# A change to a kernel

A Trainium2 kernel in Tile for eight cores. Each change is traced through the code before it is run; then its result is given, and at the end why.

## The inputs

From the reference program:

~~~python
D_MODEL = 1024
BATCH = 1
SEQ = 512
DEPTH = 1
CHUNK = 64
GMLP_GROUPS = 8
GMLP_GROUP_DIM = 64
GMLP_WIDTH = GMLP_GROUPS * GMLP_GROUP_DIM
GMLP_BLOCK = 128
DIFF_HEADS = 8
DIFF_QK_DIM = 64
DIFF_V_DIM = 2 * DIFF_QK_DIM
DIFF_QK_WIDTH = DIFF_HEADS * 2 * DIFF_QK_DIM
DIFF_WIDTH = DIFF_HEADS * DIFF_V_DIM
Q_BLOCK = 128
N_GROUPS = 4
EXPERTS_PER_GROUP = 8
N_EXPERTS = N_GROUPS * EXPERTS_PER_GROUP
EXPERT_TOPK = 2
EXPERT_HIDDEN = 512
DISPATCH_BLOCK = 256
ALPHA = (2.0 * DEPTH) ** 0.25
BETA = (8.0 * DEPTH) ** -0.25
LN_EPS = 1e-5
RMS_EPS = 1e-5
OFF_U = 0
OFF_V = OFF_U + GMLP_WIDTH
OFF_Q = OFF_V + GMLP_WIDTH
OFF_K = OFF_Q + DIFF_QK_WIDTH
OFF_VAL = OFF_K + DIFF_QK_WIDTH
OFF_GA = OFF_VAL + DIFF_WIDTH
OFF_GB = OFF_GA + D_MODEL
IN_WIDTH = OFF_GB + D_MODEL
kernel_name = 'hybrid_gmlp_diffattn_hmoe_deepnorm'
~~~

The reference program's inputs, by name, type and shape, before any split over the cores:

~~~text
x: bfloat16 [1, 512, 1024]
w_in: bfloat16 [1, 1024, 6144]
b_in: bfloat16 [1, 6144]
sg_ln_g: bfloat16 [1, 512]
sg_ln_b: bfloat16 [1, 512]
sg_w: bfloat16 [1, 8, 128, 128]
sg_b: bfloat16 [1, 8, 128]
w_branch_a: bfloat16 [1, 512, 1024]
lam_q1: bfloat16 [1, 64]
lam_k1: bfloat16 [1, 64]
lam_q2: bfloat16 [1, 64]
lam_k2: bfloat16 [1, 64]
subln_g: bfloat16 [1, 128]
w_branch_b: bfloat16 [1, 1024, 1024]
w_out: bfloat16 [1, 1024, 1024]
ln1_g: bfloat16 [1, 1024]
ln1_b: bfloat16 [1, 1024]
w_group: bfloat16 [1, 1024, 4]
b_group: bfloat16 [1, 4]
w_expert: bfloat16 [1, 1024, 32]
b_expert: bfloat16 [1, 32]
w_gate: bfloat16 [1, 32, 1024, 512]
w_up: bfloat16 [1, 32, 1024, 512]
w_down: bfloat16 [1, 32, 512, 1024]
ln2_g: bfloat16 [1, 1024]
ln2_b: bfloat16 [1, 1024]
~~~

## The kernel

This version passes the check below. Parts that the changes do not touch are left out, as marked.

~~~python
import math
from contextlib import ExitStack, nullcontext
import numpy as np
import concourse.bass as bass
import concourse.tile as tile
from concourse import mybir
from concourse.libnrt import (
    TRN2_NUM_CORES_PER_NODE,
    PhysicalAddress,
    get_dma_mask_from_physical,
    logical_to_physical_core_id,
)
BF = mybir.dt.bfloat16
F32 = mybir.dt.float32
AF = mybir.ActivationFunctionType
OP = mybir.AluOpType
AX = mybir.AxisListType
GROUPS = [list(range(8))]
ALPHA = 2.0 ** 0.25
ALL8 = ("core_a", "core_b", "hbm")
CAP = 64
ROWS = 32
PARTS = [(n, hf) for n in range(2) for hf in range(2)]
ARMS = 4 * TRN2_NUM_CORES_PER_NODE
# ... lines 25 to 37 left out
def _split(v):
    import ml_dtypes
    hi = float(np.float32(v).astype(ml_dtypes.bfloat16))
    return hi, float(np.float32(v - hi).astype(ml_dtypes.bfloat16))
def _consts():
    p = np.arange(128)
    slopes = np.zeros((8, 128), np.float32)
    alibi = np.zeros((8, 2, 512), np.float32)
    kk = np.arange(512)
    for h in range(8):
        slope = 2.0 ** -(h + 1)
        slopes[h] = slope
        alibi[h, 0] = slope * 64 * (kk // 64)
        alibi[h, 1] = slope * (kk % 64)
    return slopes, alibi
def kernel(tc, ins, outs):
# ... lines 54 to 63 left out
    ) as ps:
        def gbank(name):
            return ps.tile([128, 512], F32, name=name, tag="g", bufs=6)
        def tbank(name):
            return ps.tile([128, 1024], BF, name=name, tag="tp", bufs=2)
        ident = sb.tile([128, 128], BF, name="ident")
        xt = sb.tile([128, 4, 1024], BF, name="xt", tag="sA")
# ... lines 71 to 73 left out
        ones = sb.tile([128, 128], BF, name="ones")
# ... lines 75 to 80 left out
        actw = sb.tile([128, 2], F32, name="actw")
        nc.scalar.activation(actw[:, 0:1], ones[:, 0:1], AF.Gelu)
        pid = nc.sync.partition_id()
        apid = nc.scalar.partition_id()
        gpid = nc.gpsimd.partition_id()
        tpid = nc.tensor.partition_id()
        wgt = sb.tile([128, 8, 256], BF, name="wgt", tag="sD")
        wqk = sb.tile([128, 8, 2, 128], BF, name="wqk", tag="sE")
        wvv = sb.tile([128, 8, 192], BF, name="wvv", tag="sF")
        wu = sb.tile([128, 8, 64], BF, name="wu", tag="sG")
        win = w_in[0].rearrange("(k p) c -> p k c", p=128)
        win_qk = w_in[0][:, 1024:3072].rearrange("(k p) (j c) -> p k j c", p=128, j=2)
        nc.sync.dma_start(out=wvv[:, :, 128:192], in_=win[:, :, bass.ds(512 + pid * 64, 64)])
        nc.sync.dma_start(out=wvv[:, :, 0:128], in_=win[:, :, bass.ds(3072 + pid * 128, 128)])
        nc.sync.dma_start(out=wu[:], in_=win[:, :, bass.ds(pid * 64, 64)])
        for j in range(2):
            nc.sync.dma_start(out=wqk[:, :, j, :], in_=win_qk[:, :, j, bass.ds(pid * 128, 128)])
        nc.sync.dma_start(out=wgt[:], in_=win[:, :, bass.ds(4096 + pid * 256, 256)])
        brow = sb.tile([1, 768], BF, name="brow")
        b2 = b_in[:, :]
        nc.scalar.dma_start(out=brow[:, 0:256], in_=b2[:, bass.ds(4096 + apid * 256, 256)])
        b3 = b2[:, 1024:4096].rearrange("a (j c) -> a j c", j=3)
        nc.scalar.dma_start(
            out=brow[:, 256:640].rearrange("a (j c) -> a j c", j=3), in_=b3[:, :, bass.ds(apid * 128, 128)]
        )
        nc.scalar.dma_start(out=brow[:, 640:704], in_=b2[:, bass.ds(512 + apid * 64, 64)])
        nc.scalar.dma_start(out=brow[:, 704:768], in_=b2[:, bass.ds(apid * 64, 64)])
        rows = sb.tile([1, 704], BF, name="rows")
        roff = {}
# ... lines 110 to 117 left out
        ):
            w = ap.shape[1]
            if n in ("sg_b", "b_group", "b_expert"):
                late.append((rows[:, off : off + w], ap))
# ... lines 122 to 125 left out
        def row(a, b=None):
            return rows[:, roff[a][0] : roff[b or a][1]]
        qT = [sb.tile([66, 512], BF, name=f"qT{c}") for c in range(2)]
        kT = [sb.tile([66, 512], BF, name=f"kT{c}") for c in range(2)]
        for c in range(2):
            nc.gpsimd.memset(qT[c][64:66, :], 1.0)
            nc.gpsimd.dma_start(out=kT[c][64:66, :], in_=alibi_d[bass.ds(gpid, 1), :, :].rearrange("a p c -> (a p) c"))
        upper = sb.tile([128, 128], BF, name="upper")[:]
        nc.gpsimd.affine_select(
            out=upper, in_=ones, pattern=[[1, 128]], compare_op=OP.is_gt, fill=0.0, base=0, channel_multiplier=-1
        )
        iota1 = sb.tile([128, 64], BF, name="iota1")[:]
        nc.gpsimd.iota(
            iota1, pattern=[[1, 64]], base=1, channel_multiplier=0, allow_small_or_imprecise_dtypes=True
        )
        same = sb.tile([128, 8, 16], BF, name="same")
        nc.gpsimd.affine_select(
            out=same[:], in_=ones.rearrange("p (a c) -> p a c", a=8), pattern=[[-16, 8], [0, 16]],
            compare_op=OP.is_ge, fill=0.0, base=0, channel_multiplier=1,
        )
        nc.gpsimd.affine_select(
            out=same[:], in_=same[:], pattern=[[16, 8], [0, 16]],
            compare_op=OP.is_ge, fill=0.0, base=15, channel_multiplier=-1,
        )
        samef = same[:].rearrange("p a c -> p (a c)")
        above = sb.tile([128, 128], BF, name="above")
        nc.gpsimd.tensor_tensor(out=above[:], in0=samef, in1=upper, op=OP.mult)
        twos = sb.tile([64, 128], BF, name="twos")
        nc.gpsimd.memset(twos[:], float(CAP // ROWS))
        sel2 = sb.tile([2, 2, 64], BF, name="sel2")
        nc.gpsimd.affine_select(
            out=sel2[:], in_=ones[0:2, :].rearrange("p (a c) -> p a c", a=2), pattern=[[-1, 2], [0, 64]],
            compare_op=OP.is_equal, fill=0.0, base=0, channel_multiplier=1,
        )
        sel2 = sel2[:].rearrange("p a c -> p (a c)")
        fold = sb.tile([128, 112], BF, name="fold")
        nc.gpsimd.tensor_tensor(out=fold[:, 0:64], in0=ident[:, 0:64], in1=ident[:, 64:128], op=OP.add)
        nc.gpsimd.tensor_tensor(out=fold[:, 64:96], in0=fold[:, 0:32], in1=fold[:, 32:64], op=OP.add)
        nc.gpsimd.tensor_tensor(out=fold[:, 96:112], in0=fold[:, 64:80], in1=fold[:, 80:96], op=OP.add)
        selq = sb.tile([128, 4, 64], BF, name="selq")
        nc.gpsimd.memset(selq[:], 0.0)
        for q in range(4):
            nc.gpsimd.tensor_copy(out=selq[:, q, q * 16 : q * 16 + 16], in_=fold[:, 96:112])
        for out, in_ in late:
            nc.gpsimd.dma_start(out=out, in_=in_)
        sgw = sb.tile([128, 128], BF, name="sgw")
        nc.sync.dma_start(out=sgw[:], in_=ins["sg_w"][0, 0])
        slope = sb.tile([128, 1], F32, name="slope")
        nc.sync.dma_start(out=slope[:], in_=slope_d[bass.ds(pid, 1), :].rearrange("a p -> p a"))
        wa = sb.tile([128, 4, 128], BF, name="wa")
        wb = sb.tile([128, 8, 1024], BF, name="wb", tag="sH")
        wo = sb.tile([128, 8, 1024], BF, name="wo", tag="sI")
        lnr = sb.tile([2, 4, 512], BF, name="lnr", tag="sL")
        wr = sb.tile([128, 8, 36], BF, name="wr")
        halfm = sb.tile([128, 128], F32, name="halfmt")
        DEPTH = 6
        queue = []
        def load(out, in_, size=1, depth=DEPTH):
            with tc.issue_after(queue[-1].ins) if queue else nullcontext():
                d = nc.sync.dma_start(out=out, in_=in_)
            if len(queue) >= depth:
                tc.add_manual_dep(d.ins, queue[-depth].ins.name, dep, reason="order")
            queue.extend([d] * size)
        LN = ("ln1_g", "ln1_b", "ln2_g", "ln2_b")
        load(out=wa[:], in_=ins["w_branch_a"][0].rearrange("(p k) c -> p k c", k=4))
        wgr = sb.tile([128, 2, 4, 4], BF, name="wgr")
        wer = sb.tile([128, 2, 4, 32], BF, name="wer")
        small = [(lnr[:, j, :], ins[n][0].rearrange("(h c) -> h c", h=2)) for j, n in enumerate(LN)]
        small += [
            (t[:], ins[n][0].rearrange("(h p c) e -> p h c e", h=2, c=4))
            for t, n in ((wgr, "w_group"), (wer, "w_expert"))
        ]
        for t, n in ((wb, "w_branch_b"), (wo, "w_out")):
            half = ins[n][0].rearrange("(k p) c -> p k c", p=128)
            for q in range(4):
                c = slice(q * 256, q * 256 + 256)
                load(out=t[:, bass.ds(pid % 2 * 4, 4), c], in_=half[:, :, c], size=2, depth=7)
        wg_t = [sb.tile([128, 8, 512], BF, name=f"wg{e}") for e in range(4)]
        wu_t = [sb.tile([128, 8, 512], BF, name=f"wu{e}") for e in range(2)]
        wd_t = [sb.tile([128, 4, 1024], BF, name=f"wd{e}") for e in range(2)]
        def load_k(t, n, e, ks=range(8)):
            for k in ks:
                load(out=t[:, k, :], in_=ins[n][0, e, k * 128 : k * 128 + 128, :])
        PIECES = ((0, 512), (512, 256), (768, 256))
        def load_n(t, e, n):
            off, width = PIECES[n]
            c = slice(off, off + width)
            v = ins["w_down"][0, e].rearrange("(k p) c -> p k c", p=128)
            step = 512 // width
            for k in range(0, 4, step):
                load(out=t[:, k : k + step, c], in_=v[:, k : k + step, c])
        for e in range(2):
            load_k(wg_t[e], "w_gate", e)
            load_k(wu_t[e], "w_up", e)
        load_k(wg_t[2], "w_gate", 2, range(6))
        sta = sb.tile([128, 8, 8], F32, name="sta")
        tgr = sb.tile([128, 8, 2, 64], BF, name="tgr")
        sgr = sb.tile([128, 4, 512], BF, name="sgr")
        yar = sb.tile([128, 8, 64], BF, name="yar")
        otr = sb.tile([128, 8, 64], BF, name="otr")
        stack = ExitStack()
        cc = stack.enter_context(
            tc.collective(replica_groups=GROUPS, shared_outs=[sta[:], tgr[:], sgr[:], otr[:], yar[:], wb[:], wo[:]], sems=7)
        )
        mhalf = sb.tile([128, 4], F32, name="mhalf")
        nc.vector.memset(mhalf[:], -0.5)
        epsr = sb.tile([1, 2, 2], F32, name="epsr")
        nc.vector.memset(epsr[:], 0.0)
        nc.vector.memset(epsr[:, 0, 1:2], 4e-5)
        nc.vector.memset(epsr[:, 1, 1:2], 1e-5)
        lam_init = 0.8 - 0.6 * math.exp(0.0)
        def warm(n, data, gate=None):
            bank = gbank("warm")
            for j in range(n):
                mm = nc.tensor.matmul(bank[:, 0 : data.shape[1]], ones, data, start=True, stop=True)
                if j == 0 and gate is not None:
                    tc.add_manual_dep(mm.ins, gate.ins.name, dep, reason="order")
        warm(22, ones)
        xT = sb.tile([128, 8, 512], BF, name="xT", tag="sB")
        for i in range(4):
            tp = tbank(f"xtp{i}")
            for k in range(8):
                xp_ins = nc.tensor.transpose(tp[:, k * 128 : k * 128 + 128], xt[:, i, k * 128 : k * 128 + 128], ident)
            tpv = tp[:].rearrange("p (k t) -> p k t", k=8)
            x_ins = nc.vector.tensor_copy(out=xT[:, 0:4, i * 128 : i * 128 + 128], in_=tpv[:, 0:4, :])
            nc.scalar.copy(out=xT[:, 4:8, i * 128 : i * 128 + 128], in_=tpv[:, 4:8, :])
        val = sb.tile([128, 4, 128], BF, name="val")
        vg = sb.tile([128, 4, 64], F32, name="vg")
        def vals(i2):
            g = gbank(f"vv{i2}")
            for i in (2 * i2, 2 * i2 + 1):
                dst = g[:, (i % 2) * 192 : (i % 2) * 192 + 192]
                for k in range(8):
                    nc.tensor.matmul(
                        dst, xT[:, k, i * 128 : i * 128 + 128], wvv[:, k, :], start=k == 0, stop=False
                    )
                nc.tensor.matmul(dst, ones[0:1, :], brow[:, 512:704], start=False, stop=True)
            gv = g[:, 0:384].rearrange("p (i c) -> p i c", i=2)
            nc.scalar.activation(vg[:, 2 * i2 : 2 * i2 + 2, :], gv[:, :, 128:192], AF.Gelu)
            nc.vector.tensor_copy(out=val[:, 2 * i2 : 2 * i2 + 2, :], in_=gv[:, :, 0:128])
# ... lines 266 to 272 left out
        bcol = sb.tile([128, 5], F32, name="bcol")
        nc.vector.tensor_copy(out=bcol[:, 0:4], in_=bcp[:, 0:4])
        nc.vector.tensor_copy(out=bcol[0:64, 4:5], in_=bcp[0:64, 4:5])
        bsc = sb.tile([128, 4], F32, name="bsc")
# ... lines 277 to 281 left out
        uT = sb.tile([64, 512], BF, name="uT")
# ... lines 283 to 286 left out
        lng = sb.tile([128, 2, 64], F32, name="lng")
        nc.scalar.copy(out=lng[:].rearrange("p a c -> p (a c)"), in_=mis[:, 128:256])
        st = sb.tile([128, 2, 4], F32, name="st")
        vsq = sb.tile([128, 4, 64], F32, name="vsq", tag="sM")
# ... lines 291 to 294 left out
        idl = sb.tile([128, 2, 128], BF, name="idl")
        xsel = sb.tile([128, 2, 192], BF, name="xsel")
        hsum = sb.tile([128, 64], F32, name="hsum")
        diffm = sb.tile([128, 128], F32, name="diffm")
        st_ins = nc.vector.tensor_reduce(out=st[:, 1, :], in_=vsq[:], axis=AX.X, op=OP.add)
        inc = cc.remote_dma_broadcast_einops(
            sta[:], st[:].rearrange("p a b -> p (a b)"), remote_sem=cc.sems[0], repeat="R p f -> S p R f"
        )
        dist = sb.tile([128, 128], F32, name="dist")
        diag = sb.tile([128, 128], BF, name="diag")
        ident_s = sb.tile([128, 128], BF, name="idents")
        with tc.issue_after(nc.cur_bb.bb.instructions[-1]):
# ... lines 307 to 313 left out
            nc.gpsimd.tensor_scalar(out=ident_s[:], in0=ident, scalar1=slope[:], scalar2=None, op0=OP.mult)
        cc.wait_inc(cc.sems[0], inc, acquire=[sta[:]])
        lp = sb.tile([1, 2, 64], F32, name="lp")
        lv = row("lam_q1", "lam_k2").rearrange("a (x y c) -> a x y c", x=2, y=2)
        with tc.issue_after(st_ins.ins):
            nc.vector.tensor_tensor(out=lp[:], in0=lv[:, :, 0, :], in1=lv[:, :, 1, :], op=OP.mult)
        le = sb.tile([1, 4], F32, name="le")
# ... lines 321 to 323 left out
        lr = sb.tile([1, 1], F32, name="lr")
        onef = sb.tile([1, 128], F32, name="onef")
        nc.vector.memset(onef[:], 1.0)
        sm = sb.tile([128, 8], F32, name="sm")
        nc.vector.tensor_reduce(out=sm[:], in_=sta[:].rearrange("p r f -> p f r"), axis=AX.X, op=OP.add)
        mu = sb.tile([128, 4], F32, name="mu")
        nc.vector.tensor_scalar(out=mu[:], in0=sm[:, 0:4], scalar1=1.0 / 512, scalar2=None, op0=OP.mult)
        mu2 = sb.tile([128, 4], F32, name="mu2")
        nc.vector.tensor_tensor(out=mu2[:], in0=mu[:], in1=mu[:], op=OP.mult)
        vr = sb.tile([128, 4], F32, name="vr")
# ... lines 334 to 336 left out
        rs = sb.tile([128, 4], F32, name="rs")
        nc.vector.tensor_scalar(out=vr[:], in0=vr[:], scalar1=1e-5, scalar2=None, op0=OP.add)
        nc.gpsimd.tensor_tensor(out=rs[:], in0=vr[:], in1=mhalf[:, 0:4], op=OP.pow)
        vn = sb.tile([128, 4, 64], F32, name="vn", tag="sN")
# ... lines 341 to 345 left out
        for j in range(2):
# ... lines 347 to 349 left out
            for c in range(2):
                pc = slice(c * 64, c * 64 + 64)
                if j == 0:
                    nc.scalar.activation(qT[c][0:64, :], g[pc, :], AF.Identity, bias=bsc[pc, 2:3], scale=0.125)
# ... lines 354 to 360 left out
        with tc.issue_after(k_ins.ins):
            nc.vector.scalar_tensor_tensor(
                out=lr[:], in0=le[:, 3:4], scalar=-lam_init, in1=le[:, 2:3], op0=OP.add, op1=OP.subtract
            )
        swp = tbank("swp")
        swT = sb.tile([128, 128], BF, name="swT")
        with tc.issue_after(qk_ins.ins):
            nc.tensor.transpose(swp[:, 0:128], sgw[:], ident)
        with tc.issue_after(k_ins.ins):
            nc.vector.tensor_copy(out=swT[:], in_=swp[:, 0:128])
            nc.vector.memset(swT[64:128, 0:64], 0.0)
        mis2 = gbank("mis2")
        nc.tensor.matmul(mis2[:, 0:1], onef[:], lr[:], start=True, stop=True)
        nlam = sb.tile([128, 1], F32, name="nlam")
        with tc.issue_after(k_ins.ins):
            nc.vector.tensor_copy(out=nlam[:], in_=mis2[:, 0:1])
        subc = sb.tile([128, 1], F32, name="subc")
        nc.vector.tensor_scalar(out=subc[:], in0=mis[:, 0:1], scalar1=1.0 - lam_init, scalar2=None, op0=OP.mult)
        vn1 = sb.tile([128, 4, 64], F32, name="vn1")
        nc.gpsimd.tensor_tensor(
            out=vn1[:], in0=vn[:], in1=lng[:, 0, :].unsqueeze(1).to_broadcast([128, 4, 64]), op=OP.mult
        )
        vn2 = sb.tile([128, 4, 64], BF, name="vn2")
        v2_ins = nc.gpsimd.tensor_tensor(
            out=vn2[:], in0=vn1[:], in1=lng[:, 1, :].unsqueeze(1).to_broadcast([128, 4, 64]), op=OP.add
        )
        with tc.issue_after(v2_ins.ins):
            for arm in tc.SwitchCoreId([mybir.EngineType.Pool], n=ARMS):
                rank = arm.logical % 8
                node = arm.logical - rank
                src, dst = (
                    logical_to_physical_core_id(node + r, arm.node_id_4 & 1, trn_type="TRN2") for r in (rank, rank ^ 1)
                )
                to = PhysicalAddress.from_phys(dst)
                mine_k = slice(rank % 2 * 4, rank % 2 * 4 + 4)
                for j, t in enumerate((wb, wo)):
                    cc.remote_dma(
                        t[:, mine_k, :], t[:, mine_k, :], remote_sem=cc.sems[5 + j], pid=to.pnc, routing_id=to.rid,
                        dma_engine_mask=get_dma_mask_from_physical(src, dst),
                    )
                    cc.wait_inc(
                        cc.sems[5 + j], bin(get_dma_mask_from_physical(dst, src)).count("1"), acquire=[t[:]]
                    )
            for out, in_ in small:
                nc.gpsimd.dma_start(out=out, in_=in_)
            nc.gpsimd.tensor_tensor(out=hsum[:], in0=ident[:, 0:64], in1=ident[:, 64:128], op=OP.add)
            for j in range(2):
                nc.gpsimd.tensor_scalar(
                    out=halfm[:, j * 64 : j * 64 + 64], in0=hsum[:], scalar1=0.5, scalar2=None, op0=OP.mult
                )
            nc.gpsimd.tensor_tensor(out=diffm[:], in0=ident, in1=halfm[:], op=OP.subtract)
            for j, v in enumerate((hi, lo)):
                nc.gpsimd.tensor_scalar(out=idl[:, j, :], in0=ident, scalar1=v, scalar2=None, op0=OP.mult)
            nc.gpsimd.memset(xsel[:], 0.0)
            for j, v in enumerate((hi2, lo2)):
                nc.gpsimd.tensor_scalar(
                    out=xsel[:, j, 64:128], in0=ident[:, bass.ds((gpid % 2) * 64, 64)], scalar1=v, scalar2=None,
                    op0=OP.mult,
                )
        def scores(i):
            nk = (i + 1) * 128
            nm = sb.tile([128, 2], F32, name=f"nm{i}")
            l = sb.tile([128, 2], F32, name=f"l{i}")
            if i > 1:
                sp = [gbank(f"s{i}{c}")[:, 0:nk] for c in range(2)]
            else:
                s2 = gbank(f"s{i}")[:, 0 : 2 * nk].rearrange("p (c k) -> p c k", c=2)
                sp = [s2[:, c, :] for c in range(2)]
            for c in range(2):
                nc.tensor.matmul(sp[c], qT[c][:, i * 128 : nk], kT[c][:, 0:nk], start=True, stop=False)
                nc.tensor.matmul(sp[c][:, i * 128 : nk], ident_s[:], diag[:], start=False, stop=True)
                if i > 1:
                    nc.vector.tensor_reduce(out=nm[:, c : c + 1], in_=sp[c], axis=AX.X, op=OP.max, negate=True)
            if i < 2:
                nc.vector.tensor_reduce(out=nm[:], in_=s2, axis=AX.X, op=OP.max, negate=True)
            es = []
            for c in range(2):
                e = sb.tile([128, nk], BF, name=f"e{i}{c}")
                nc.scalar.activation(e[:], sp[c], AF.Exp, bias=nm[:, c : c + 1], accum_out=l[:, c : c + 1])
                es.append(e)
            return es, l
        def weights(i, es, l):
            nk = (i + 1) * 128
            r = sb.tile([128, 2], F32, name=f"r{i}")
            nc.vector.reciprocal(r[:], l[:])
            dg = wk.tile([128, 2, 128], BF, name="dg")
# ... lines 447 to 457 left out
            ats = wk.tile([128, 512], BF, name="ats")
# ... lines 459 to 463 left out
        oT = sb.tile([128, 512], BF, name="oT")
        r_ins = []
        def values(i, ats):
# ... lines 467 to 472 left out
            ms = sb.tile([128, 1], F32, name=f"ms{i}")
            osq = wk.tile([128, 128], F32, name="osq")
            nc.scalar.activation(osq[:], o[:, 0:128], AF.Square, scale=128.0 ** -0.5, accum_out=ms[:])
            rr = sb.tile([128, 1], F32, name=f"rr{i}")
# ... lines 477 to 479 left out
        def finish(i, o, rr, _):
            on = wk.tile([128, 128], BF, name="on")
            nc.vector.tensor_scalar(out=on[:], in0=o[:, 0:128], scalar1=rr[:], scalar2=None, op0=OP.mult)
            otp = tbank(f"otp{i}")
            t_ins = nc.tensor.transpose(otp[:, 0:128], on[:], ident)
            o_ins = nc.vector.tensor_scalar(
                out=oT[:, i * 128 : i * 128 + 128], in0=otp[:, 0:128], scalar1=subc[:], scalar2=None, op0=OP.mult
            )
            return t_ins, o_ins
        tg = sb.tile([128, 2, 512], BF, name="tg", tag="sK")
        def gates():
            for j in range(2):
                g = gbank(f"gt{j}")
                for k in range(8):
                    nc.tensor.matmul(
                        g[:], wgt[:, k, j * 128 : j * 128 + 128], xT[:, k, :], start=k == 0, stop=k == 7
                    )
                    if k == 7:
                        nc.scalar.activation(tg[:, j, :], g[:], AF.Tanh, bias=bsc[:, j : j + 1], scale=0.5)
                    yield
        gate_steps = gates()
        def gate(n):
            for _ in range(n):
                next(gate_steps, None)
# ... lines 504 to 512 left out
        for i in range(4):
            dst = gm[0:64, i * 128 : i * 128 + 128]
            nc.tensor.matmul(dst, vn2[:, i, :], swT[:], start=True, stop=False)
            nc.tensor.matmul(dst, ones[0:1, 0:64], row("sg_b"), start=False, stop=True)
        sgT = sb.tile([64, 512], BF, name="sgT")
        nc.vector.tensor_tensor(out=sgT[:], in0=uT[:], in1=gm[0:64, :], op=OP.mult)
        inc = cc.remote_dma_broadcast_einops(
            sgr[:], sgT[:], remote_sem=cc.sems[2], repeat="R (t c) f -> S (R t) c f", sizes={"c": 4}
        )
        cc.wait_inc(cc.sems[2], inc, acquire=[sgr[:]])
        gate(2)
        ov3 = values(3, at3)
        at1 = weights(1, *sc1)
        gate(2)
        def send_gates(j):
            return cc.remote_dma_broadcast_einops(
                tgr[:, :, j, :], tg[:, j, :], remote_sem=cc.sems[1], rearrange="R p (S f) -> S p R f"
            )
        ov2 = values(2, at2)
# ... lines 532 to 540 left out
        with tc.issue_after(t_ins.ins):
            ya = gbank("ya")
            for c in range(4):
                ya_mm = nc.tensor.matmul(ya[:], wa[:, c, :], sgr[:, c, :], start=c == 0, stop=c == 3)
        yas = sb.tile([128, 512], BF, name="yas")
        nc.scalar.copy(out=yas[:], in_=ya[:])
        inc = cc.remote_dma_broadcast_einops(
            yar[:], yas[:], remote_sem=cc.sems[4], rearrange="R p (S f) -> S p R f"
        )
        cc.wait_inc(cc.sems[4], inc, acquire=[yar[:]])
        with tc.issue_after(ya_mm.ins):
            finish(1, *ov1)
        last_o, o_ins = finish(0, *ov0)
        inc = cc.remote_dma_broadcast_einops(
            otr[:], oT[:], remote_sem=cc.sems[3], rearrange="R p (S f) -> S p R f"
        )
        cc.wait_inc(cc.sems[3], inc, acquire=[otr[:]])
        inc_g += send_gates(1)
        cc.wait_inc(cc.sems[1], inc_g, acquire=[tgr[:]])
        lnp = {}
        for j, n in enumerate(LN):
            g = gbank("lnb" + n)
            with tc.issue_after(last_o.ins):
                nc.tensor.matmul(g[:], sel2, lnr[:, j, :], start=True, stop=True)
            t = sb.tile([128, 512], BF, name=n + "_t")
            nc.scalar.copy(out=t[:], in_=g[:])
            lnp[n] = t
        stack.close()
        with tc.issue_after(r_ins[-1].ins):
            nc.gpsimd.tensor_copy(out=wr[:, :, 0:4], in_=wgr[:].rearrange("p h c e -> p (h c) e"))
            nc.gpsimd.tensor_copy(out=wr[:, :, 4:36], in_=wer[:].rearrange("p h c e -> p (h c) e"))
        mx = gbank("mx")
        for j in range(2):
            for hf in range(2):
                nc.tensor.matmul(
                    mx[:], xsel[:, j, 64 - hf * 64 : 192 - hf * 64],
                    xt[:, bass.ds(tpid // 2, 1), hf * 512 : hf * 512 + 512].rearrange("p a c -> p (a c)"),
                    start=j + hf == 0, stop=False, skip_group_check=True,
                )
        tgv = tgr[:].rearrange("p r j t -> p (r j t)")
        zT = sb.tile([128, 8, 64], BF, name="zT")
        z1 = sb.tile([128, 512], BF, name="z1", tag="sz0")[:]
        z2 = sb.tile([128, 512], BF, name="z2", tag="sz1")[:]
        zTf = zT[:].rearrange("p m t -> p (m t)")
        nc.vector.scalar_tensor_tensor(
            out=z1, in0=tgv[:, 0:512], scalar=1.0, in1=yar[:].rearrange("p r t -> p (r t)"), op0=OP.add, op1=OP.mult
        )
        zt_ins = None
        for hf in range(2):
            yb = gbank(f"yb{hf}")
            for m in range(4 * hf, 4 * hf + 4):
                for k in range(8):
                    nc.tensor.matmul(
                        yb[:, (m % 4) * 64 : (m % 4) * 64 + 64], wb[:, k, m * 128 : m * 128 + 128], otr[:, k, :],
                        start=k == 0, stop=k == 7,
                    )
            sl = slice(hf * 256, hf * 256 + 256)
            with tc.issue_after(zt_ins.ins) if hf else nullcontext():
                nc.vector.scalar_tensor_tensor(
                    out=z2[:, sl], in0=tgv[:, 512 + hf * 256 : 768 + hf * 256], scalar=1.0, in1=yb[:, 0:256],
                    op0=OP.add, op1=OP.mult,
                )
            zt_ins = nc.vector.tensor_tensor(out=zTf[:, sl], in0=z1[:, sl], in1=z2[:, sl], op=OP.add)
        for k in range(8):
            for hf in range(2):
                nc.tensor.matmul(
                    mx[hf * 64 : hf * 64 + 64, :], zT[:, k, :], wo[:, k, hf * 512 : hf * 512 + 512],
                    start=False, stop=k == 7, skip_group_check=True,
                )
        def layer_bank(nm, n):
            pm = gbank(nm + "pm")
            nc.tensor.matmul(pm[:, 0:2], onef[:], epsr[:, n, :], start=True, stop=False, skip_group_check=True)
            return pm
        def layer_stats(bs, nm, pm, root=False):
            mv = sb.tile([128, 2], F32, name=nm + "mv")
            nc.vector.bn_aggr(out=mv[:], in_=bs[:])
            if root:
                nc.tensor.matmul(pm[:, 0:2], halfm[:], mv[:], start=False, stop=True, skip_group_check=True)
                pmean = gbank(nm + "pmean")
                nc.tensor.matmul(pmean[:, 0:1], halfm[:], mv[:, 0:1], start=True, stop=True, skip_group_check=True)
                va = sb.tile([128, 1], F32, name=nm + "va")
                rstd = sb.tile([128, 1], F32, name=nm + "rstd")
                nc.scalar.activation(va[:], pm[:, 0:1], AF.Square, bias=mv[:, 0:1], scale=-1.0)
                nc.scalar.activation(rstd[:], pm[:, 1:2], AF.Sqrt, bias=va[:])
                return pmean, rstd
            nc.tensor.matmul(pm[:, 0:2], halfm[:], mv[:], start=False, stop=True, skip_group_check=True)
            nc.tensor.matmul(pm[:, 2:3], diffm[:], mv[:, 0:1], start=True, stop=True, skip_group_check=True)
            mm = pm
            va = sb.tile([128, 1], F32, name=nm + "va")
            nc.vector.tensor_scalar(
                out=va[:], in0=pm[:, 2:3], scalar1=pm[:, 2:3], scalar2=pm[:, 1:2], op0=OP.mult, op1=OP.add
            )
            rstd = sb.tile([128, 1], F32, name=nm + "rstd")
            nc.gpsimd.tensor_tensor(out=rstd[:], in0=va[:], in1=mhalf[:, 0:1], op=OP.pow)
            return mm, rstd
        def layer_apply(s, gam, bet, out, mean, rstd, pieces, inner=False):
            t = sb.tile([128, 512], F32, name="lnt", tag="lnt")
            w = 512 // pieces
            cols = [slice(n * w, n * w + w) for n in range(pieces)]
            def centre(c):
                return nc.vector.scalar_tensor_tensor(
                    out=t[:, c], in0=s[:, c], scalar=mean[:, 0:1], in1=gam[:, c], op0=OP.subtract, op1=OP.mult
                )
            def scale(c):
                return nc.vector.scalar_tensor_tensor(
                    out=out[:, c], in0=t[:, c], scalar=rstd[:], in1=bet[:, c], op0=OP.mult, op1=OP.add
                )
# ... lines 648 to 660 left out
        hall = sb.tile([128, 4, 1024], BF, name="hall", tag="sA")
        Er = sb.tile([128, 4, 4], F32, name="Er")
        Fr = sb.tile([128, 4, 1], F32, name="Fr")
        rec = sb.tile([128, ROWS // 16, 1024], BF, name="rec")
        mostr = sb.tile([128, 8, 1], F32, name="mostr")
        cc = stack.enter_context(
            tc.collective(replica_groups=GROUPS, shared_outs=[hall[:], Er[:], Fr[:], rec[:], mostr[:]], sems=7)
        )
        hb = sb.tile([128, 512], BF, name="hb")
        pm1 = layer_bank("l1", 0)
        bs1 = sb.tile([128, 6], F32, name="bs1")
        nc.vector.bn_stats(out=bs1[:], in_=mx[:])
        mean, rstd = layer_stats(bs1, "l1", pm1)
        layer_apply(mx, lnp["ln1_g"], lnp["ln1_b"], hb, mean, rstd, 1)
        inc = 0
        for hf in range(2):
            inc += cc.remote_dma_broadcast_einops(
                hall[:, :, hf * 512 : hf * 512 + 512], hb[hf * 64 : hf * 64 + 64, :], remote_sem=cc.sems[0],
                repeat="R (q t) f -> S (R t) q f", sizes={"q": 4},
            )
        cc.wait_inc(cc.sems[0], inc, acquire=[hall[:]])
        htp = tbank("htp")
        for c in range(4):
# ... lines 684 to 686 left out
        hT = sb.tile([128, 4, 128], BF, name="hT")
        nc.vector.tensor_copy(out=hT[:].rearrange("p c t -> p (c t)"), in_=htp[:, 0:512])
        lgp = gbank("lgp")
        for hf in range(2):
            for c in range(4):
                nc.tensor.matmul(
                    lgp[0:64, 0:36], hT[:, c, hf * 64 : hf * 64 + 64], wr[:, hf * 4 + c, :],
                    start=hf == 0 and c == 0, stop=False,
                )
        nc.tensor.matmul(lgp[0:64, 0:36], ones[0:1, 0:64], row("b_group", "b_expert"), start=False, stop=True)
        warm(6, hb[:])
        lg = lgp[0:64, 0:36]
        ngx = sb.tile([64, 1], F32, name="ngx")
        nc.vector.tensor_reduce(out=ngx[:], in_=lg[:, 0:4], axis=AX.X, op=OP.max, negate=True)
        ge = sb.tile([64, 4], F32, name="ge")
        gs = sb.tile([64, 1], F32, name="gs")
        pen = sb.tile([64, 4], F32, name="pen")
        pen_ins = nc.vector.tensor_scalar(out=pen[:], in0=lg[:, 0:4], scalar1=ngx[:], scalar2=0.0, op0=OP.add, op1=OP.is_lt)
        em = sb.tile([64, 32], F32, name="em")
# ... lines 706 to 710 left out
        tc.add_manual_dep(ge_ins.ins, em_ins.ins.name, dep, reason="order")
        nt = sb.tile([64, 1], F32, name="nt")
        nc.vector.tensor_reduce(out=nt[:], in_=em[:], axis=AX.X, op=OP.max, negate=True)
        ee = sb.tile([64, 32], F32, name="ee")
# ... lines 715 to 717 left out
        t8 = sb.tile([64, 8], F32, name="t8")
        nc.vector.max(out=t8[:], in_=em[:])
        ek = sb.tile([64, 32], F32, name="ek")
        esum = sb.tile([64, 1], F32, name="esum")
# ... lines 722 to 724 left out
        inc = cc.remote_dma_broadcast_einops(
            Er[:], ek[:], remote_sem=cc.sems[1], rearrange="R (q t) (S e) -> S (R t) q e", sizes={"q": 4}
        )
        cc.wait_inc(cc.sems[1], inc, acquire=[Er[:]])
        rinv = sb.tile([64, 1], F32, name="rinv")
        with tc.issue_after(ek_ins.ins):
            nc.vector.tensor_tensor(out=rinv[:], in0=esum[:], in1=gs[:], op=OP.mult)
            w_ins = nc.vector.reciprocal(rinv[:], rinv[:])
        inc = cc.remote_dma_broadcast_einops(
            Fr[:], rinv[:], remote_sem=cc.sems[6], repeat="R (q t) f -> S (R t) q f", sizes={"q": 4}
        )
        cc.wait_inc(cc.sems[6], inc, acquire=[Fr[:]])
        goes = sb.tile([64, 8], BF, name="goes")
        with tc.issue_after(w_ins.ins):
# ... lines 739 to 743 left out
        tc.add_manual_dep(queue[first].ins, pen_ins.ins.name, dep, reason="order")
        warm(1, hb[:], ek_ins)
        mk = sb.tile([128, 4, 4], BF, name="mk")
# ... lines 747 to 755 left out
        pos = sb.tile([128, 4, 4], BF, name="pos")
# ... lines 757 to 762 left out
        most = sb.tile([128, 1], F32, name="most")
        nc.vector.tensor_reduce(out=most[:], in_=tot[:, 0:12], axis=AX.X, op=OP.max)
        inc = cc.remote_dma_broadcast_einops(mostr[:], most[:], remote_sem=cc.sems[5], repeat="R p f -> S p R f")
        cc.wait_inc(cc.sems[5], inc, acquire=[mostr[:]])
        P01 = sb.tile([128, 16, CAP], BF, name="P01", tag="sF")
        PW = sb.tile([128, 16, CAP], BF, name="PW", tag="sG")
        posf = pos[:].rearrange("p q e -> p (q e)")
        Wr = sb.tile([128, 4, 4], F32, name="Wr")
# ... lines 771 to 778 left out
        posx = sb.tile([128, 16], F32, name="posx")
# ... lines 780 to 787 left out
        xeT = sb.tile([128, 8, 256], BF, name="xeT", tag="sD")
        for h in range(2):
# ... lines 790 to 796 left out
            for j in range(2):
                dst = xeT[:, 4 * h + 2 * j : 4 * h + 2 * j + 2, :].rearrange("p k s -> p (k s)")
                if j == 0:
                    nc.vector.tensor_copy(out=dst, in_=d[j][:])
                else:
                    nc.scalar.copy(out=dst, in_=d[j][:])
        NB = ROWS // 16
        come = sb.tile([128, 4], BF, name="come")
# ... lines 805 to 812 left out
        pc = sb.tile([128, 4], BF, name="pc")
        nc.vector.scalar_tensor_tensor(out=pc[:], in0=pu[:, 0:4], scalar=1.0, in1=come[:], op0=OP.add, op1=OP.mult)
        pg = sb.tile([64, 8], BF, name="pg")
# ... lines 816 to 818 left out
        oh = sb.tile([128, 4, ROWS], BF, name="oh")
# ... lines 820 to 823 left out
        back = sb.tile([128, 4 * NB, 8, 16], BF, name="back", tag="sL")
# ... lines 825 to 829 left out
        og = sb.tile([64, NB, 8, 16], BF, name="og", tag="sN")
# ... lines 831 to 835 left out
        PT = sb.tile([128, 2, 4, 128], BF, name="PT", tag="sK")
        PB = sb.tile([128, 2, NB, 128], BF, name="PB", tag="sM")
        mine = sb.tile([128, NB, 64], BF, name="mine")
        wu23 = sb.tile([128, 2, 8, 512], BF, name="wu23", tag="sI")
        wd23 = sb.tile([128, 2, 4, 1024], BF, name="wd23", tag="sH")
# ... lines 841 to 848 left out
        ys = sb.tile([128, 2, 1024], BF, name="ys", tag="sE")
        hhs = []
        for pr in range(2):
# ... lines 852 to 863 left out
            sl = wk.tile([128, 512], BF, name="sl")
            sl_ins = nc.scalar.activation(sl[:], gp[:], AF.Silu)
            hh = sb.tile([128, 2, 4, 64], BF, name=f"hh{pr}")
# ... lines 867 to 885 left out
        mosta = sb.tile([128, 1], F32, name="mosta")
        nc.vector.tensor_reduce(out=mosta[0:1, :], in_=mostr[0:1], axis=AX.XY, op=OP.max)
        mosti = sb.tile([128, 1], mybir.dt.int32, name="mosti")
        nc.vector.tensor_copy(out=mosti[0:1, :], in_=mosta[0:1, :])
        part = sb.tile([128, 4, 1024], BF, name="part", tag="sB")
        for n, (off, width) in enumerate(PIECES):
            cs = slice(off, off + width)
            for pr in range(2):
                yp = gbank(f"yp{pr}{n}")
                for k in range(4):
                    for a in range(2):
                        nc.tensor.matmul(
                            yp[a * 64 : a * 64 + 64, 0:width], hhs[pr][:, a, k, :], wd_t[2 * pr + a][:, k, cs],
                            start=k == 0, stop=k == 3,
                        )
                if pr == 0:
                    nc.vector.tensor_copy(out=ys[:, pr, cs], in_=yp[:, 0:width])
                else:
                    nc.scalar.copy(out=ys[:, pr, cs], in_=yp[:, 0:width])
            for q in range(NB):
                cp = gbank(f"cp{n}{q}")
                for pr in range(2):
                    nc.tensor.matmul(cp[:, 0:width], PB[:, pr, q, :], ys[:, pr, cs], start=pr == 0, stop=pr == 1)
                if q % 2 == 0:
                    nc.vector.tensor_copy(out=part[:, q, cs], in_=cp[:, 0:width])
                else:
                    nc.scalar.copy(out=part[:, q, cs], in_=cp[:, 0:width])
            inc = cc.remote_dma_broadcast_einops(
                rec[:, 0:NB, cs], part[:, 0:NB, cs], remote_sem=cc.sems[2 + n], rearrange="R (S t) q f -> S (R t) q f"
            )
            if n == 0:
                tc.add_manual_dep(nc.cur_bb.bb.instructions[-1], queue[-4].ins.name, dep, reason="order")
            cc.wait_inc(cc.sems[2 + n], inc, acquire=[rec[:, 0:NB, cs]])
        stack.close()
        fin = sb.tile([128, 2, 8, 256], BF, name="fin")
        with tc.issue_after(pw_ins.ins):
            nc.gpsimd.memset(fin[:], 0.0)
        ob = sb.tile([128, 512], BF, name="ob")
        ov = outs[0][0].rearrange("(r t) d -> t r d", t=64)
        def tail(cc, tag, pick, rows, blocks):
            acc = gbank(tag + "acc")
            pm2 = layer_bank(tag + "l2", 1)
            bs2 = sb.tile([128, 6], F32, name=tag + "bs2")
            for j in range(2):
                nc.tensor.matmul(acc[:], idl[:, j, :], hb[:], start=j == 0, stop=False, skip_group_check=True)
            for off, width in PIECES:
                hs, os_ = slice(off // 512 * 64, off // 512 * 64 + 64), slice(off % 512, off % 512 + width)
                for q in range(blocks):
                    nc.tensor.matmul(
                        acc[hs, os_], pick[:, q, :], rows[:, q, off : off + width],
                        start=False, stop=q == blocks - 1, skip_group_check=True,
                    )
# ... lines 938 to 940 left out
            for arm in tc.SwitchCoreId([mybir.EngineType.Pool, mybir.EngineType.SP, mybir.EngineType.Activation], n=ARMS):
# ... lines 942 to 945 left out
                ]
                to = PhysicalAddress.from_phys(phys[0])
                for n, hf in PARTS if rank else ():
                    pr = slice(hf * 64, hf * 64 + 64)
                    cc.remote_dma(
                        fin[pr, n, rank, :], ob[pr, n * 256 : n * 256 + 256], remote_sem=cc.sems[2 * n + hf],
                        pid=to.pnc, routing_id=to.rid,
                        dma_engine_mask=get_dma_mask_from_physical(phys[rank], phys[0]),
                    )
                if rank == 0:
                    cc.wait_entry_barrier(synchronizes=[fin[:]])
                    total = sum(bin(get_dma_mask_from_physical(p, phys[0])).count("1") for p in phys[1:])
                    for n, hf in PARTS:
                        cc.wait_inc(cc.sems[2 * n + hf], total, acquire=[fin[hf * 64 : hf * 64 + 64, n]])
                    own = ov[:, 0, :].rearrange("t (h n c) -> n h t c", h=2, n=2)
                    nc.sync.dma_start(out=own[0], in_=ob[:, 0:256])
                    nc.gpsimd.dma_start(out=own[1], in_=ob[:, 256:512])
                    for n, hf in PARTS:
                        off = hf * 512 + n * 256
                        eng = nc.sync if hf == 0 else nc.scalar
                        eng.dma_start(out=ov[:, 1:8, off : off + 256], in_=fin[hf * 64 : hf * 64 + 64, n, 1:8])
        count = nc.values_load(mosti[0:1, 0:1], min_val=0, max_val=512)
        with tc.If(count <= CAP, preferred_fallthrough_block=True) as fits:
            with tc.collective(replica_groups=GROUPS, shared_outs=[fin[:]], sems=4) as cc:
                tail(cc, "f", mine, rec, NB)
        with fits.Else():
            nc.vector.memset(part[:], 0.0)
            nc.vector.tensor_scalar(out=posx[:], in0=posx[:], scalar1=float(CAP), scalar2=None, op0=OP.add)
            with tc.For_i(0, 512 // CAP, 1):
# ... lines 975 to 997 left out
                for pr in range(2):
# ... lines 999 to 1007 left out
                    sl = wk.tile([128, 512], BF, name="sl")
# ... lines 1009 to 1017 left out
                for n in range(2):
                    cs = slice(n * 512, n * 512 + 512)
                    for pr in range(2):
                        yp = gbank(f"oy{pr}{n}")
# ... lines 1022 to 1033 left out
            rec2 = fin[:].rearrange("p a b c -> p (a b c)").rearrange("p (q c) -> p q c", q=4)
            with tc.collective(replica_groups=GROUPS, shared_outs=[rec2], sems=1) as c2:
                inc = c2.remote_dma_broadcast_einops(
                    rec2, part[:], remote_sem=c2.sems[0], rearrange="R (S t) q f -> S (R t) q f"
                )
                c2.wait_inc(c2.sems[0], inc, acquire=[rec2])
            nc.vector.tensor_copy(out=part[:], in_=rec2)
            with tc.collective(replica_groups=GROUPS, shared_outs=[fin[:]], sems=4) as cc:
                tail(cc, "o", selq, part, 4)
~~~

## The check

Each version is built for the chip and then run in the instruction-level simulator with its race detector on. The run must end, and the outputs must be finite and agree with the reference within bounds. A version can fail by a data race, a semaphore race, a deadlock, NaN or inf, wrong values, a read of memory that it has not written, or a refusal by the build. The simulator fills memory that was never written with NaN and refuses most reads of bytes that still belong to an earlier tile. Tile gives a tile its slot at its first write; tiles of one tag take their slots in the order in which the code first writes them, while other ready work may be reordered; a deadlock over slots is found when the kernel is built.

## Change 1, to the kernel above

~~~diff
--- before.py
+++ after.py
@@ -173,8 +173,17 @@
         slope = sb.tile([128, 1], F32, name="slope")
         nc.sync.dma_start(out=slope[:], in_=slope_d[bass.ds(pid, 1), :].rearrange("a p -> p a"))
         wa = sb.tile([128, 4, 128], BF, name="wa")
-        wb = sb.tile([128, 8, 1024], BF, name="wb", tag="sH")
-        wo = sb.tile([128, 8, 1024], BF, name="wo", tag="sI")
+        wb = sb.tile([128, 4, 8, 256], BF, name="wb", tag="sH")
+        wo = sb.tile([128, 2, 8, 512], BF, name="wo", tag="sI")
+        sta = sb.tile([128, 8, 8], F32, name="sta")
+        tgr = sb.tile([128, 8, 2, 64], BF, name="tgr")
+        sgr = sb.tile([128, 4, 512], BF, name="sgr")
+        yar = sb.tile([128, 8, 64], BF, name="yar")
+        otr = sb.tile([128, 8, 64], BF, name="otr")
+        stack = ExitStack()
+        cc = stack.enter_context(
+            tc.collective(replica_groups=GROUPS, shared_outs=[sta[:], tgr[:], sgr[:], otr[:], yar[:], wb[:], wo[:]], sems=7)
+        )
         lnr = sb.tile([2, 4, 512], BF, name="lnr", tag="sL")
         wr = sb.tile([128, 8, 36], BF, name="wr")
         halfm = sb.tile([128, 128], F32, name="halfmt")
@@ -197,9 +206,12 @@
         ]
         for t, n in ((wb, "w_branch_b"), (wo, "w_out")):
             half = ins[n][0].rearrange("(k p) c -> p k c", p=128)
-            for q in range(4):
-                c = slice(q * 256, q * 256 + 256)
-                load(out=t[:, bass.ds(pid % 2 * 4, 4), c], in_=half[:, :, c], size=2, depth=7)
+            parts, width = t.shape[1], t.shape[3]
+            for q in range(parts):
+                load(
+                    out=t[:, q, bass.ds(pid % 2 * 4, 4), :], in_=half[:, :, q * width : q * width + width],
+                    size=8 // parts, depth=7,
+                )
         wg_t = [sb.tile([128, 8, 512], BF, name=f"wg{e}") for e in range(4)]
         wu_t = [sb.tile([128, 8, 512], BF, name=f"wu{e}") for e in range(2)]
         wd_t = [sb.tile([128, 4, 1024], BF, name=f"wd{e}") for e in range(2)]
@@ -218,15 +230,6 @@
             load_k(wg_t[e], "w_gate", e)
             load_k(wu_t[e], "w_up", e)
         load_k(wg_t[2], "w_gate", 2, range(6))
-        sta = sb.tile([128, 8, 8], F32, name="sta")
-        tgr = sb.tile([128, 8, 2, 64], BF, name="tgr")
-        sgr = sb.tile([128, 4, 512], BF, name="sgr")
-        yar = sb.tile([128, 8, 64], BF, name="yar")
-        otr = sb.tile([128, 8, 64], BF, name="otr")
-        stack = ExitStack()
-        cc = stack.enter_context(
-            tc.collective(replica_groups=GROUPS, shared_outs=[sta[:], tgr[:], sgr[:], otr[:], yar[:], wb[:], wo[:]], sems=7)
-        )
         mhalf = sb.tile([128, 4], F32, name="mhalf")
         nc.vector.memset(mhalf[:], -0.5)
         epsr = sb.tile([1, 2, 2], F32, name="epsr")
@@ -395,7 +398,7 @@
                 mine_k = slice(rank % 2 * 4, rank % 2 * 4 + 4)
                 for j, t in enumerate((wb, wo)):
                     cc.remote_dma(
-                        t[:, mine_k, :], t[:, mine_k, :], remote_sem=cc.sems[5 + j], pid=to.pnc, routing_id=to.rid,
+                        t[:, :, mine_k, :], t[:, :, mine_k, :], remote_sem=cc.sems[5 + j], pid=to.pnc, routing_id=to.rid,
                         dma_engine_mask=get_dma_mask_from_physical(src, dst),
                     )
                     cc.wait_inc(
@@ -591,7 +594,7 @@
             for m in range(4 * hf, 4 * hf + 4):
                 for k in range(8):
                     nc.tensor.matmul(
-                        yb[:, (m % 4) * 64 : (m % 4) * 64 + 64], wb[:, k, m * 128 : m * 128 + 128], otr[:, k, :],
+                        yb[:, (m % 4) * 64 : (m % 4) * 64 + 64], wb[:, m // 2, k, m % 2 * 128 : m % 2 * 128 + 128], otr[:, k, :],
                         start=k == 0, stop=k == 7,
                     )
             sl = slice(hf * 256, hf * 256 + 256)
@@ -604,7 +607,7 @@
         for k in range(8):
             for hf in range(2):
                 nc.tensor.matmul(
-                    mx[hf * 64 : hf * 64 + 64, :], zT[:, k, :], wo[:, k, hf * 512 : hf * 512 + 512],
+                    mx[hf * 64 : hf * 64 + 64, :], zT[:, k, :], wo[:, hf, k, :],
                     start=False, stop=k == 7, skip_group_check=True,
                 )
         def layer_bank(nm, n):
~~~

### Trace

1. The diff, hunk by hunk.
 - Hunk 1: `wb` becomes [128, 4, 8, 256] and `wo` [128, 2, 8, 512], on the same tags sH and sI. `sta, tgr, sgr, yar, otr`, `stack` and the first `tc.collective(... sems=7)` move up, ahead of `lnr` and the load queue.
 - Hunk 2: the `wb`/`wo` loads become 4 pieces of 256 columns and 2 pieces of 512, with `size=8 // parts`.
 - Hunk 3: the old place of those tiles and the collective is removed.
 - Hunk 4: the pair exchange slices `t[:, :, mine_k, :]`; sems[5] and sems[6].
 - Hunk 5: the stationary operand of `yb` is reindexed.
 - Hunk 6: the moving operand of `mx` is reindexed.

2. Space. `wb` has 4*8*256 = 8192 bf16 elements per partition and `wo` has 2*8*512 = 8192. Both match the former 8*1024. The five receive tiles keep their shapes. Growth is zero.

3. Names. `stack`, `cc` and the five tiles are now bound earlier. The first printed use of `cc` is the `sta` broadcast, which comes later. `stack.close()` and the re-entry for the second collective are unchanged. `t.shape[1], t.shape[3]` gives (4, 256) and (2, 512). `ap.shape[1]` in the `rows` loop shows that access patterns have a shape; here it is asked of a tile, which is created with one.

4. The load loop by hand, with `half` viewed as p, k, c.
 - `wb` q=0: out `t[:, 0, ds(pid%2*4, 4), :]` is [128, 4, 256]; in `half[:, :, 0:256]` is [128, 4, 256], the same source slice as before.
 - `wb` q=3 takes columns 768:1024.
 - `wo` q=0 takes [128, 4, 512] from 0:512, and q=1 from 512:1024.
 - The dynamic offset is 0 or 4 with count 4, inside the 8 of that dim. Dim 0 alone carries partitions, and the innermost run is contiguous.

5. Does the queue arithmetic shift? `wa` leaves length 1. The `wb` pieces take it to 3, 5, 7, 9. Piece q=3 sees length 7 and depends on `queue[-7]` = entry 0, `wa`. `wo` q=0 sees length 9, depends on entry 2 (`wb` q=0) and raises the length to 13. `wo` q=1 depends on entry 6 (`wb` q=2) and raises it to 17. The old loop also ended at 1+8+8 = 17, so later positions such as `queue[first]` and `queue[-4]` keep their distances. The next load, at depth 6, depends on entry 11 (`wo` q=0). Every edge points backwards, so there is no cycle.

6. Column mapping of `wb`. The old columns were m*128; the new ones are part m//2, offset m%2*128. m=0 gives part 0, 0:128. m=3 gives part 1, 128:256, that is 256+128 = 384 = 3*128. m=7 gives part 3, 128:256, that is 768+128 = 896. The index k is now dim 2, running over 8. The operand is [128, 128] with unit step, legal as stationary in SBUF, and `yb` columns are untouched.

7. Mapping of `wo`. The old slice was k, hf*512:+512; the new one is `wo[:, hf, k, :]`, [128, 512]. hf=0 was loaded from columns 0:512 and hf=1 from 512:1024. The output is 512 fp32 columns, one bank, with the same start and stop flags. Values agree.

8. The exchange. For an even rank `mine_k` = 0:4; for an odd rank it is 4:8. Source and destination are [128, 4, 4, 256] for `wb`, which is four runs of 1024 elements at step 2048, and two runs of 2048 at step 4096 for `wo`. `rank ^ 1` supplies the other half of k in every part. After one exchange all 8 values of k are filled in all parts, so step 6 never meets unwritten bytes. The wait counts engines of the mask, `bin(get_dma_mask_from_physical(dst, src)).count("1")`, and not runs, so the split does not change the total.

9. The serious question: the collective now opens before the local loads, so a peer may be told that `wb`/`wo` are ready while this core's loads are in flight. Can a peer's write meet a local load?
 - Core 0 loads k 0:4 of each part; its peer, core 1, writes k 4:8.
 - In part 0 of `wb`, per partition, the load covers elements 0:1024 and the remote write 1024:2048. In part 3 they cover 6144:7168 and 7168:8192.
 - In `wo`, part 1, they cover 4096:6144 and 6144:8192.
 - On odd cores the two are exchanged. The bytes never meet, although the strided remote write brackets the load's range as an envelope. These two DMA writes without order, to disjoint bytes in SBUF, are no race.

10. Could the send read its half before it has been loaded? The loads write `t[:, q, ds(pid % 2 * 4, 4), :]` earlier in code order, and `cc.remote_dma` reads `t[:, :, mine_k, :]` of the same tile. Tile tracks read-after-write on the tile; the load's runtime offset lies within 0:8, so its possible range meets the read. The move did not put the loads after the send. That dependency does not go through the collective's entry.

11. Could the matmuls run before the foreign half lands? `cc.wait_inc(cc.sems[5 + j], ..., acquire=[t[:]])` covers the whole tile and precedes the readers. The own half is a separate traced writer of the same tile, so both halves stand before `yb` and `mx`.

12. Could the early opening expose a slot held by an earlier tile? `wb` and `wo` are the first printed holders of sH and sI; `wd23` and `wu23` come much later, after `stack.close()`. The five receive tiles have tags of their own. `sta` was already shared without a local write in the passing version.

13. Semaphores and hangs. All seven semaphores keep their roles: 0 stats, 1 gates, 2 `sgr`, 3 `otr`, 4 `yar`, 5 and 6 the exchange. The entry no longer has loads of the shared tiles ahead of it, so it has fewer reasons to wait. The loads are local DMAs on SP and need no data from a peer. The exchange needs the peer's loads, which do not need the exchange. No cycle appears. As for DMA order, the Trainium skill's DMA page (DMA: Bandwidth & Descriptors) says that two DMAs on one queue are not ordered and that only the full completion count is; the send relies on step 10's dependency and not on queue position.

14. What remains is whether the builder accepts local writes into a shared tile after entry. The passing lines show local reads of `wb` inside the collective but no local DMA write to a shared tile there. The Trainium skill does not say, and no printed line forbids it. Left-out lines might still use the old three-dim index of `wb` or `wo`; the printed consumers are all converted.

15. Weighing. Layout, queue counts, semaphore totals and dependencies all agree. The riskiest new access is the peer's remote write into `wb`/`wo` while local loads may still run; it is closed by `mine_k = slice(rank % 2 * 4, rank % 2 * 4 + 4)` against `bass.ds(pid % 2 * 4, 4)`, which keep the halves disjoint. A data race would be the next candidate, if overlaps were judged by envelope. The forecast is a pass.

Verdict before the run: it passes the check (chance of passing: 75 in 100).

### Result

The version was refused by the build.

~~~text
AssertionError: expected contiguous dims after the partition dim: ap=[[8192, 128], [2048, 4], [256, 4], [1, 256]]
~~~

## Trying a fix

The printed `ap` belongs to the `wb` operand of `cc.remote_dma`, `t[:, :, mine_k, :]`. `wb` is [128, 4, 8, 256], so a partition holds 8192 elements, a part 2048 and a value of k 256. `mine_k` keeps 4 of 8, a run of 4*256 = 1024, while the next part starts at 2048. The dims after the partition are therefore not contiguous. The old `t[:, mine_k, :]` was one run of 4096. Hunk 4, on hunk 1's layout, set this off; `wo` has the same gap, 2048 against 4096. Each send has to supply one run per partition. Sending part by part keeps the new layout and the single loads. Each send adds its engines' increments, so the one wait per tile must announce `t.shape[1]` times the mask's count. A wait per part on the same semaphore could count another part's increments.

~~~diff
--- before.py
+++ after.py
@@ -398,10 +398,12 @@
                 mine_k = slice(rank % 2 * 4, rank % 2 * 4 + 4)
                 for j, t in enumerate((wb, wo)):
-                    cc.remote_dma(
-                        t[:, :, mine_k, :], t[:, :, mine_k, :], remote_sem=cc.sems[5 + j], pid=to.pnc, routing_id=to.rid,
-                        dma_engine_mask=get_dma_mask_from_physical(src, dst),
-                    )
+                    for q in range(t.shape[1]):
+                        cc.remote_dma(
+                            t[:, q, mine_k, :], t[:, q, mine_k, :], remote_sem=cc.sems[5 + j], pid=to.pnc,
+                            routing_id=to.rid, dma_engine_mask=get_dma_mask_from_physical(src, dst),
+                        )
                     cc.wait_inc(
-                        cc.sems[5 + j], bin(get_dma_mask_from_physical(dst, src)).count("1"), acquire=[t[:]]
+                        cc.sems[5 + j], t.shape[1] * bin(get_dma_mask_from_physical(dst, src)).count("1"),
+                        acquire=[t[:]],
                     )
             for out, in_ in small:
~~~

Each operand is now 4*256 = 1024 elements of `wb` or 4*512 = 2048 of `wo` in one run. The waits announce four and two times the mask's count, matching four and two sends. Space and the disjoint halves do not change. A wrong multiple would hang or race, but every send uses the same mask. The larger doubt is the early collective, with local loads into shared tiles after its entry, which the build has not yet shown to be sound. A pass is likelier than not. Chance of passing: 72 in 100.

The patched version passed the check.

The pass confirms that sending part by part meets the builder's rule and that counts of four and two masks fit the sends; the patched version was not run on a chip. The patch cures the fault and keeps the new layout, the loads and the early collective. It gives up the single send per tile and adds no `cc.wait_inc`. The early opening of the collective passed only together with the rest, so no run tested it alone.

## Why change 1 failed

The rule comes from the message: behind the partition dim, the dims of an operand of `cc.remote_dma` have to merge into one contiguous run. Before the change, `wb` and `wo` were [128, 8, 1024], so choosing half of k with `t[:, mine_k, :]` left nothing out between its rows; that layout protected the same call.

On a chip. The build refuses this version, so no program exists and nothing reaches a chip.

The trace in hindsight. Step 8 went wrong. It worked out the very shape, "four runs of 1024 elements at step 2048", and used it only for coverage and the wait count. It never asked whether `cc.remote_dma` takes an operand with gaps. Step 4 looked at contiguity, but for the local loads, and step 14 put the builder's doubt on local writes after entry instead; the patched version keeps those writes and passed. Step 15 counted the layout among the things that agree and named the peer's write as the riskiest new access; the layout of the send's operand was what the build refused.

The contrast was printed: the old operand was one run of 4096 elements, and the operands of the send in `tail`, `fin[pr, n, rank, :]` and `ob[pr, n * 256 : n * 256 + 256]`, are each one run of 256. Of the printed `cc.remote_dma` calls, the changed one alone has a gap. The exact assertion stands in no printed line, so the code could raise the suspicion but not prove the refusal.

Step 11 says that `cc.wait_inc` "precedes the readers"; more exactly, it executes nothing by default, and this core's later accesses to `t[:]` wait for the count.

To carry over. When a change alters the layout or the slice of a buffer that `cc.remote_dma` reads or writes, write out the steps and counts of both operands and check that the dims after the partition merge into one run; if the send must be split and its pieces share one semaphore, announce to `cc.wait_inc` the sum of their counts, which under one mask is the number of sends times the mask's count.
